# Transformer layer with two feed-forward blocks, paged attention and gated convolution

A Trainium2 kernel in Tile, and a series of changes to it. Each change is traced through the code, then its result is given.

`build` collects the layer as a list of `steps`, and `run_steps` walks them, loading weight tiles ahead into the eight `raw` slots of `rawp`. Each weight half is split on ScalarE and VectorE into `whi` and `wlo`, five slots each, and TensorE sums three products per activation row into PSUM banks tagged `mm`, `kt` or `va`. Evacuations and norms are issued directly or queued by `defer` and run a set number of chunks later. Activations stay in SBUF as `h`, with pools such as `f1`, `kt`, `tq`, `kq` and `vx` opened and closed around the phases that use them. Tile derives the semaphores, and `tc.keep_in_program_order` pins selected loads, splits and table loads.

## The inputs

The reference program's inputs, by name, type and shape:

~~~text
x_prompt: float32 [1, 256, 2048]
x_sample: float32 [8, 4, 2048]
p_prompt: float32 [1, 1, 256, 256]
p_sample: float32 [1, 8, 4, 256]
cache_k: float32 [1, 80, 128, 8, 128]
cache_v: float32 [1, 80, 128, 8, 128]
cache_logf: float32 [1, 80, 128, 8]
state_conv: float32 [1, 8, 2, 1024]
page_table: int32 [8, 8]
norm_ffn1: float32 [1, 2048]
w_ffn1_gate: float32 [1, 2048, 5632]
w_ffn1_up: float32 [1, 2048, 5632]
w_ffn1_down: float32 [1, 5632, 2048]
norm_mix: float32 [1, 2048]
w_in: float32 [1, 2048, 6152]
b_f: float32 [1, 8]
conv_w: float32 [1, 3, 1024]
norm_conv_out: float32 [1, 1024]
norm_attn_out: float32 [1, 1024]
w_out: float32 [1, 2048, 2048]
norm_ffn2: float32 [1, 2048]
w_ffn2_gate: float32 [1, 2048, 5632]
w_ffn2_up: float32 [1, 2048, 5632]
w_ffn2_down: float32 [1, 5632, 2048]
norm_ple: float32 [1, 2048]
w_ple_gate: float32 [1, 2048, 2048]
w_ple_proj: float32 [1, 256, 2048]
norm_final: float32 [2048]
~~~

## The kernel

This version passes the check below.

~~~python
from contextlib import ExitStack
import numpy as np
import concourse.bass as bass
import concourse.tile as tile
from concourse import mybir
F32 = mybir.dt.float32
F32R = mybir.dt.float32r
I32 = mybir.dt.int32
AF = mybir.ActivationFunctionType
ALU = mybir.AluOpType
AX = mybir.AxisListType
PSUM = bass.MemoryType.PSUM
DRAM = bass.MemoryType.DRAM
P = 128
D = 2048
KT = D // P
SEQ = 256
DB = 8
DT = 4
NS = DB * DT
NT = SEQ + NS
DFF = 5632
NH = 8
CB = 8
PAGES = 8
PLE = 256
EPS = 1e-6
SCALE = P ** -0.5
NEG = -1e30
UE = 2 + SEQ + DB * 6
RAW = 8
HALVES = 5
MANUAL = False
BANKS = dict(mm=3, kt=3, va=2)
KSTEP = 3
WEIGHTS = 4
VPAGES = 3
AHEAD = 12
WARM = 5
VSTEP = 2.7
GAINS = ("norm_ffn1", "norm_mix", "norm_ffn2", "norm_ple", "norm_final", "norm_conv_out", "norm_attn_out", "conv_w")
A_ROWS = dict(norm_ffn1=D, norm_mix=D, norm_ffn2=D, norm_ple=D, norm_final=D, norm_conv_out=CB * P, norm_attn_out=NH * P,
              conv_w=3 * CB * P)
CONST_COLS = {}
def constants():
    rows = np.arange(P)
    hc, b, half, t = rows // 32, rows % 32 // 8, rows % 8 // 4, rows % 4
    h = 4 * half + hc
    parts = []
    def put(name, a):
        a = np.asarray(a, np.float32)
        full = np.zeros((P, a.shape[1]), np.float32)
        full[: a.shape[0]] = a
        at = sum(x.shape[1] for x in parts)
        CONST_COLS[name] = (a.shape[0], at, at + a.shape[1])
        parts.append(full)
    put("ident", np.eye(P))
    put("ones", np.ones((P, 1)))
    put("mean", np.full((P, P), 1.0 / D))
    put("iota", rows[:, None])
    put("headmask", (rows % 8 // 4 * 4 + rows % 32 // 8)[:, None] == np.arange(NH)[None])
    put("tri", np.where(np.arange(P)[None] <= rows[:, None], 0.0, NEG))
    cb, ct = np.arange(NS) // DT, np.arange(NS) % DT
    for g in range(2):
        own = (cb[None] == (b + 4 * g)[:, None])
        put(f"newmask{g}", np.where(own & (ct[None] <= t[:, None]), 0.0, NEG))
        put(f"newself{g}", own & (ct[None] == t[:, None]))
    put("fold", rows[:, None] % 32 == np.arange(NH)[None])
    put("tri32", (cb[:, None] == cb[None]) & (ct[:, None] <= ct[None]))
    pb, pg = np.arange(64) // PAGES, np.arange(64) % PAGES
    put("tri64", (pb[:, None] == pb[None]) & (pg[:, None] < pg[None]))
    put("sel64", pb[:, None] == cb[None])
    put("headsel", np.arange(NH)[:, None] == h[None])
    return np.concatenate(parts, 1)
def build(nc, tc, ctx, A, O):
    def pool(name, bufs=1, to=ctx, **k):
        return to.enter_context(tc.tile_pool(name=name, bufs=bufs, reuse_waits="tile", **k))
    v, s, g, pe, sy = nc.vector, nc.scalar, nc.gpsimd, nc.tensor, nc.sync
    cst = pool("cst")
    xp = pool("xp")
    rawp = pool("rawp")
    wsp = pool("wsp", HALVES)
    drp = pool("drp", space=DRAM)
    ps = pool("ps", 1, space=PSUM)
    def bank(tag, bufs):
        return ps.tile([P, 512], F32, name=tag, tag=tag, bufs=bufs)
    def mmbank():
        return bank("mm", BANKS["mm"])
    spare = {"tags": ("kt",), "at": 0}
    def ktbank():
        names = [n for n in spare["tags"] for _ in range(BANKS[n])]
        spare["at"] += 1
        n = names[spare["at"] % len(names)]
        return bank(n, BANKS[n])
    cols = A["consts"].shape[1]
    C = cst.tile([P, cols], F32, name="consts")
    h = cst.tile([P, KT, NT], F32, name="h")
    def const(name):
        r, a, b = CONST_COLS[name]
        return C[:r, a:b]
    ident = const("ident")
    gT = cst.tile([P, 120], F32, name="gT")
    G = {}
    at = 0
    for name in GAINS:
        G[name] = at
        at += A_ROWS[name] // P
    def gain(name, k):
        a = G[name] + k
        return gT[:, a:a + 1]
    bf = cst.tile([NH, 1], F32, name="bf")
    wf = cst.tile([P, KT, NH], F32, name="wf")
    pidx = cst.tile([64, 1], I32, name="pidx")
    ptb = cst.tile([P, 64], I32, name="ptb")
    idx = cst.tile([P, 64], I32, name="idx")
    def small_loads():
        for to, src in ((bf, A["b_f"].rearrange("(h o) -> h o", o=1)),
                        (wf, A["w_in"][:, 6144:6152].rearrange("(k p) c -> p k c", p=P)),
                        (pidx, A["page_table"].rearrange("b (g o) -> (b g) o", o=1)),
                        (ptb, A["page_table"].rearrange("b g -> (b g)").partition_broadcast(P))):
            tc.keep_in_program_order(sy.dma_start(to, src))
        v.tensor_scalar(idx, ptb, float(P), const("iota"), ALU.mult, ALU.add)
    rs = cst.tile([P, NT], F32, name="rs")
    acc = cst.tile([P, NT], F32, name="acc")
    acc2 = cst.tile([P, NT], F32, name="acc2")
    ones = const("ones").to_broadcast([P, NT])
    ra = cst.tile([P, NT], F32, name="ra")
    eps = cst.tile([P, 1], F32, name="eps")
    v.memset(eps, EPS)
    def log_tables():
        tc.keep_in_program_order(s.preload_act_table_set("natural_log_exp_and_others"))
    def inv_rms(out, parts, width, load=True):
        b = ktbank()
        m = b[:, :NT]
        for i, x in enumerate(parts):
            pe.matmul(m, const("mean"), x, start=i == 0, stop=i == len(parts) - 1)
        if load:
            log_tables()
        c = float(D // width)
        s.activation(ra, m, AF.Ln, bias=eps, scale=c)
        s.activation(out, ra, AF.Exp, scale=-0.5)
        v.scalar_tensor_tensor(ra, out, -0.5 * c, out, ALU.mult, ALU.mult)
        v.scalar_tensor_tensor(ra, m, EPS / c, ra, ALU.add, ALU.mult)
        v.scalar_tensor_tensor(out, ra, 1.5, out, ALU.add, ALU.mult)
    def norm_scale(out, squares, width, chunks):
        defer(lambda: inv_rms(out, [squares], width), chunks)
    def split(hi, lo, x, gcol):
        return (s.activation(hi, x, AF.Copy, scale=gcol),
                v.scalar_tensor_tensor(lo, x, gcol, hi.bitcast(F32), ALU.mult, ALU.subtract))
    X = {}
    def new_x():
        X["hi"] = xp.tile([P, KT, NT], F32R, name="xh", tag="xh")
        X["lo"] = xp.tile([P, KT, NT], F32R, name="xl", tag="xl")
    def make_x(k, gname, work):
        split(X["hi"][:, k, :], X["lo"][:, k, :], h[:, k, :], gain(gname, k))
        squares(k, work)
    def squares(k, work, last_on_v=2, pin=False):
        if k == 0:
            i = s.activation(acc, h[:, k, :], AF.Square)
        else:
            sq = work.tile([P, NT], F32, name="sq", tag="sq", bufs=2)
            i = s.activation(sq, h[:, k, :], AF.Square)
            (v if k >= KT - last_on_v else g).tensor_tensor(acc, acc, sq, ALU.add)
        if pin:
            tc.keep_in_program_order(i)
    steps = []
    items = []
    state = dict(wslot=0, pages=0, through=False, ahead=RAW, loaded=0, split=0, used=0, halves_used=0, chunk=0, lead=HALVES)
    def load_upto(n):
        while state["loaded"] < min(n, len(items)):
            it = items[state["loaded"]]
            if it["kind"] == "p" and "vx" not in W:
                return
            if it["kind"] == "w":
                state["wslot"] = (state["wslot"] + 1) % (WEIGHTS if state["pages"] and not state["through"] else RAW)
                t = rawp.tile([P, it["nk"], 256], F32, name="wraw", tag=f"raw{state['wslot']}")
                src = it["src"].rearrange("(k p) c -> p k c", p=P)
                if state["loaded"] == 0:
                    tc.keep_in_program_order(sy.dma_start(t[:, :2], src[:, :2]))
                    d = sy.dma_start(t[:, 2:], src[:, 2:])
                else:
                    d = sy.dma_start(t, src)
                if state["used"] < 24:
                    tc.keep_in_program_order(d)
            elif it["kind"] == "k":
                t = W["kt"][0].tile([P, 4, NH, P], F32, name="KT", tag="KT", bufs=2)
                for i, r in enumerate(it["rows"]):
                    g.indirect_dma_start(out=t[:, i].rearrange("p h s -> p (h s)"), out_offset=None, in_=it["src"],
                                         in_offset=bass.IndirectOffsetOnAxis(ap=r, axis=0))
            else:
                t = page_tile()
                g.indirect_dma_start(out=t, out_offset=None, in_=it["src"],
                                     in_offset=bass.IndirectOffsetOnAxis(ap=it["rows"], axis=0))
            it["tile"] = t
            state["loaded"] += 1
    def page_tile():
        own = ([(rawp, f"raw{i}") for i in range(WEIGHTS, RAW)] + [(W["vx"][0], f"v{i}") for i in range(VPAGES)]
               + [(W["mix"][0], "wideb")])
        n = state["pages"]
        state["pages"] += 1
        p, tag = own[n] if n < len(own) - 1 else own[(n + 1) % len(own)]
        return p.tile([P, 9 * P] if tag == "wideb" else [P, NH * P], F32, name="page", tag=tag)[:, :NH * P]
    halves = []
    def split_upto(n):
        while state["split"] < min(n, len(halves)):
            it, j = halves[state["split"]]
            if "tile" not in it:
                return
            x = it["tile"][:, j:j + 2, :]
            hi = wsp.tile([P, 2, 256], F32R, name="whi", tag="whi")
            lo = wsp.tile([P, 2, 256], F32R, name="wlo", tag="wlo")
            s.activation(hi, x, AF.Copy)
            v.tensor_tensor(lo, x, hi.bitcast(F32), ALU.subtract)
            it["parts"][j] = (hi, lo)
            state["split"] += 1
    def weight(src, k0, nk, c0):
        return dict(kind="w", src=src[k0 * P:(k0 + nk) * P, c0:c0 + 256], nk=nk, parts={})
    def page(src, j):
        return dict(kind="p", src=src, rows=idx[:, j:j + 1])
    def pair(src, c0, kts, act, evac, k_of=lambda k: k, late=0, tag="mm"):
        st = {}
        out = []
        chunks = [kts[i:i + 4] for i in range(0, len(kts), 4)]
        for ci, ks in enumerate(chunks):
            it = weight(src, ks[0], len(ks), c0)
            def fn(ci=ci, ks=ks, it=it):
                if ci == 0:
                    st["ps"] = [bank(tag, BANKS[tag]) for _ in range(2)]
                last = ci == len(chunks) - 1
                split_upto(state["halves_used"] + state["lead"])
                state["chunk"] += 1
                for b in range(2):
                    o = st["ps"][b][:, :NT]
                    for j, k in enumerate(ks):
                        hi, lo = it["parts"][j // 2 * 2]
                        w = slice(b * P, b * P + P)
                        xh, xl = act(k_of(k))
                        f = ci == 0 and j == 0
                        l = last and j == len(ks) - 1
                        pe.matmul(o, hi[:, j % 2, w], xh, start=f, stop=False)
                        pe.matmul(o, hi[:, j % 2, w], xl, start=False, stop=False)
                        pe.matmul(o, lo[:, j % 2, w], xh, start=False, stop=l)
                    if b == 0:
                        run_deferred()
                    if last and late:
                        defer(lambda b=b, o=o: evac(b, o), late)
                    elif last:
                        evac(b, o)
                state["halves_used"] += len(ks) // 2
            out.append(([it], fn))
        return out
    def run_steps():
        for its, _ in steps:
            items.extend(its)
            for it in its:
                if it["kind"] == "w":
                    halves.extend((it, j) for j in range(0, it["nk"], 2))
        for its, fn in steps:
            load_upto(state["used"] + state["ahead"])
            fn()
            state["used"] += len(its)
    def do(fn):
        steps.append(([], fn))
    deferred = []
    def defer(fn, chunks=1):
        deferred.append((state["chunk"] + chunks, fn))
    def run_deferred(force=False):
        due = [d for d in deferred if force or d[0] <= state["chunk"]]
        for d in due:
            deferred.remove(d)
        for _, fn in due:
            fn()
    def xact(k):
        return X["hi"][:, k, :], X["lo"][:, k, :]
    def ffn(wg, wu, wd, nextgain, work):
        npairs = DFF // 256
        groups = [range(0, 3), range(3, 6)] + [range(p, p + 4) for p in range(6, npairs, 4)]
        H = {}
        for gi, grp in enumerate(groups):
            firstg = gi == 0 and nextgain == "norm_mix"
            def start():
                H["hi"] = work().tile([P, 8, NT], F32R, name="hh", tag="hh", bufs=2)
                H["lo"] = work().tile([P, 8, NT], F32R, name="hl", tag="hl", bufs=2)
            do(start)
            for pi, pr in enumerate(grp):
                sg = {}
                def gate(b, o, sg=sg):
                    w = work()
                    t = w.tile([P, NT], F32, name="tg", tag="tg", bufs=2)
                    v.tensor_tensor(t, o, rs, ALU.mult)
                    u = w.tile([P, NT], F32, name="sg", tag="sg", bufs=2)
                    s.activation(u, t, AF.Silu)
                    r = w.tile([P, NT], F32, name="sr", tag="sr", bufs=3)
                    g.tensor_tensor(r, u, rs, ALU.mult)
                    sg[b] = r
                def up(b, o, sg=sg, pi=pi):
                    t = work().tile([P, NT], F32, name="hd", tag="hd", bufs=2)
                    v.tensor_tensor(t, o, sg[b], ALU.mult)
                    k = 2 * pi + b
                    s.activation(H["hi"][:, k, :], t, AF.Copy)
                    v.tensor_tensor(H["lo"][:, k, :], t, H["hi"][:, k, :].bitcast(F32), ALU.subtract)
                lead = firstg and pi == 0
                gs = pair(wg, pr * 256, list(range(KT)), xact, gate, **(dict(late=5 if lead else 2, tag="va") if pr == 0 else {}))
                us = pair(wu, pr * 256, list(range(KT)), xact, up, **(dict(late=4, tag="kt") if lead else {}))
                steps.extend([x for gu in zip(gs, us) for x in gu] if lead else gs + us)
            k0 = grp[0] * 2
            nb = 2 * len(grp)
            lastg = gi == len(groups) - 1
            for ob in range(KT // 2):
                def down(b, o, ob=ob, lastg=lastg):
                    k = 2 * ob + b
                    v.scalar_tensor_tensor(h[:, k, :], o, 0.5, h[:, k, :], ALU.mult, ALU.add)
                    if lastg:
                        if k == 0:
                            new_x()
                        make_x(k, nextgain, work())
                steps.extend(pair(wd, ob * 256, list(range(k0, k0 + nb)),
                                  lambda k: (H["hi"][:, k, :], H["lo"][:, k, :]), down, k_of=lambda k, k0=k0: k - k0))
        do(lambda: norm_scale(rs, acc, D, 3))
    W = {}
    def opened(name, side="left"):
        st = ExitStack()
        W[name] = (pool(name, to=st, side=side), st)
    def closed(name):
        W.pop(name)[1].close()
    def x_load(a, b):
        tc.keep_in_program_order(sy.dma_start(h[:, a:b, :], A["x"][:, a:b, :]))
    def x_split(a, b):
        for k in range(a, b):
            for i in split(X["hi"][:, k, :], X["lo"][:, k, :], h[:, k, :], gain("norm_ffn1", k)):
                tc.keep_in_program_order(i)
    def x_squares(c):
        for k in range(4 * c, 4 * c + 4):
            squares(k, W["f1"][0], 8, True)
    new_x()
    do(lambda: opened("f1"))
    ffn(A["w_ffn1_gate"], A["w_ffn1_up"], A["w_ffn1_down"], "norm_mix", lambda: W["f1"][0])
    do(lambda: closed("f1"))
    def first(c):
        run = steps[2 + c][1]
        def fn():
            if c == 0:
                x_split(0, 2)
                split_upto(1)
                x_split(2, 4)
                state["lead"] = HALVES - 1
            if c == 1:
                x_split(4, 8)
                state["lead"] = HALVES
            if c in (2, 4):
                x_split(4 + 2 * c, 8 + 2 * c)
            run()
            if c >= 4:
                x_squares(c - 4)
            if c == 7:
                norm_scale(rs, acc, D, 2)
        steps[2 + c] = (steps[2 + c][0], fn)
    for c in range(8):
        first(c)
    steps.insert(200, ([], lambda: opened("kt", "right")))
    def later_loads():
        small_loads()
    steps.insert(44, ([], later_loads))
    s.dma_start(gT, A["gains"])
    log_tables()
    v.memset(acc, 0.0)
    idle = mmbank()
    for _ in range(WARM):
        pe.matmul(idle[:, :NT], acc[:, :P], acc, start=True, stop=True)
    for its, _ in steps[2:10]:
        items.extend(its)
    for c in range(4):
        x_load(4 * c, 4 * c + (2 if c == 0 else 4))
        load_upto(2 * c + 1)
        if c == 0:
            x_load(2, 4)
        load_upto(2 * c + 2)
    items.clear()
    tc.keep_in_program_order(sy.dma_start(C, A["consts"]))
    M = {}
    q, k_, za, zc = [None] * NH, [None] * NH, [None] * NH, [None] * CB
    def ttile(i, dt, name):
        return W["tq"][0].tile([P, NT], dt, name=name, tag=f"t{i}")
    FS = drp.tile([DB, NH, PAGES, P], F32, name="FS")
    FP = drp.tile([NH, SEQ], F32, name="FP")
    def fweights():
        wg = M["wf"] = W["fp"][0].tile([P, KT, 32], F32, name="wg")
        g.memset(wg, 0.0)
        v.tensor_tensor(wg[:, :, :NH], wf, gT[:, G["norm_mix"]:G["norm_mix"] + KT].unsqueeze(2).to_broadcast([P, KT, NH]), ALU.mult)
    def fgate():
        fb = mmbank()
        for k in range(KT):
            c = 32 * (k % 4)
            pe.matmul(fb[c:c + 32, :NT], M["wf"][:, k, :], h[:, k, :], start=k < 4, stop=k >= KT - 4, tile_position=(0, c))
        part = W["fp"][0].tile([P, NT], F32, name="fpart")
        s.activation(part, fb[:, :NT], AF.Copy)
        defer(lambda: flogs(part))
    def flogs(part):
        fp = W["fp"][0]
        fps = ktbank()
        pe.matmul(fps[:NH, :NT], const("fold"), part, start=True, stop=True)
        def t8(name):
            return fp.tile([NH, NT], F32, name=name)
        z, a, e, u, L, m = (t8(n) for n in ("fz", "fa", "fe", "fu", "fL", "fm"))
        v.tensor_tensor(z, fps[:NH, :NT], rs[:NH, :], ALU.mult)
        v.tensor_scalar(z, z, bf, None, ALU.add)
        v.scalar_tensor_tensor(a, z, -1.0, z, ALU.mult, ALU.max)
        s.activation(e, a, AF.Exp, scale=-1.0)
        v.tensor_scalar(u, e, 1.0, None, ALU.add)
        s.activation(L, u, AF.Ln)
        v.tensor_scalar(m, u, 1.0, None, ALU.subtract)
        v.tensor_tensor(e, e, m, ALU.subtract)
        v.reciprocal(u, u)
        v.tensor_tensor(e, e, u, ALU.mult)
        v.tensor_tensor(L, L, e, ALU.add)
        v.tensor_scalar(z, z, 0.0, None, ALU.min)
        lf = t8("lf")
        v.tensor_tensor(lf, z, L, ALU.subtract)
        FT = fp.tile([NH, SEQ], F32, name="FT")
        v.tensor_tensor_scan(FT, ones[:NH, :SEQ], lf[:, :SEQ], 0.0, ALU.mult, ALU.add)
        g.dma_start(FP, FT)
        g.dma_start(O["logfT"], lf)
        defer(lambda: f_natural(lf, FT), 4)
    def f_past():
        fp = W["fp"][0]
        lp = fp.tile([64, P, NH], F32, name="lp")
        g.indirect_dma_start(out=lp.rearrange("p t h -> p (t h)"), out_offset=None, in_=A["cache_logf"],
                             in_offset=bass.IndirectOffsetOnAxis(ap=pidx[:, 0:1], axis=0))
        cum = fp.tile([64, NH, P], F32, name="cum")
        for i in range(NH):
            v.tensor_tensor_scan(cum[:, i, :], ones[:64, :P], lp[:, :, i], 0.0, ALU.mult, ALU.add)
        tot = fp.tile([64, NH], F32, name="tot")
        v.tensor_copy(tot, cum[:, :, P - 1])
        M["tot"] = tot
        def prefix():
            pp = ktbank()
            pe.matmul(pp[:64, :NH], const("tri64"), tot, start=True, stop=True)
            pre = fp.tile([64, NH], F32, name="pre")
            v.tensor_copy(pre, pp[:64, :NH])
            for i in range(NH):
                v.tensor_scalar(cum[:, i, :], cum[:, i, :], pre[:, i:i + 1], None, ALU.add)
            for b in range(DB):
                g.dma_start(FS[b].rearrange("h g t -> g h t"), cum[b * PAGES:(b + 1) * PAGES])
        defer(prefix, 2)
    def f_natural(lf, FT):
        fp = W["fp"][0]
        np_ = ktbank()
        nat = cst.tile([P, 40], F32, name="nat")
        for j in range(2):
            pe.transpose(np_[:, 16 + j * NH:16 + j * NH + NH], FT[:, j * P:j * P + P], ident[:NH, :NH])
        pe.transpose(np_[:NS, 32:40], lf[:, SEQ:], ident[:NH, :NH])
        v.tensor_copy(nat[:, 16:32], np_[:, 16:32])
        v.tensor_copy(nat[:NS, 32:40], np_[:NS, 32:40])
        M["nat"] = nat
        def f_new():
            pn = ktbank()
            pe.matmul(pn[:NS, :NH], const("tri32"), nat[:NS, 32:40], start=True, stop=False)
            pe.matmul(pn[:NS, :NH], const("sel64"), M["tot"], start=False, stop=True)
            Fn = fp.tile([NS, NH], F32, name="Fn")
            v.tensor_copy(Fn, pn[:NS, :NH])
            defer(lambda: f_turn(Fn))
        def f_turn(Fn):
            pt = ktbank()
            pe.transpose(pt[:NH, :NS], Fn, ident[:NS, :NS])
            FnT = fp.tile([NH, NS], F32, name="FnT")
            v.tensor_copy(FnT, pt[:NH, :NS])
            defer(lambda: f_rows(FnT))
        def f_rows(FnT):
            px = ktbank()
            pe.matmul(px[:, :NS], const("headsel"), FnT, start=True, stop=True)
            Fx = fp.tile([P, NS], F32, name="Fx")
            v.tensor_copy(Fx, px[:, :NS])
            M["newbias"], M["Fq"] = [], []
            for gi in range(2):
                nb = cst.tile([P, NS], F32, name=f"nbias{gi}")
                v.tensor_tensor(nb, const(f"newmask{gi}"), Fx, ALU.subtract)
                d = fp.tile([P, NS], F32, name=f"fd{gi}")
                v.tensor_tensor(d, Fx, const(f"newself{gi}"), ALU.mult)
                fq = cst.tile([P, 1], F32, name=f"fq{gi}")
                v.tensor_reduce(fq, d, AX.X, ALU.add)
                M["newbias"].append(nb)
                M["Fq"].append(fq)
        defer(f_new)
    def qk_evac(dst, base, scale, name):
        def fn(i):
            def evac(b, o):
                hh = 2 * i + b
                t = ttile(base + hh, F32, name)
                if scale is None:
                    v.tensor_tensor(t, o, rs, ALU.mult)
                else:
                    v.scalar_tensor_tensor(t, o, scale, rs, ALU.mult, ALU.mult)
                dst[hh] = t
                if scale is None:
                    g.dma_start(O["kT"][hh], t)
            return evac
        return fn
    def natural(dst_prompt, dst_sample, src):
        t = ktbank()
        pe.transpose(t[:, 0:P], src[:, 0:P], ident)
        pe.transpose(t[:, P:2 * P], src[:, P:2 * P], ident)
        pe.transpose(t[:NS, 2 * P:3 * P], src[:, SEQ:], ident)
        v.tensor_copy(dst_prompt, t[:, :2 * P].rearrange("p (j c) -> p j c", c=P))
        v.tensor_copy(dst_sample, t[:NS, 2 * P:3 * P])
    def v_evac(i):
        def evac(b, o):
            hh = 2 * i + b
            t = W["cv"][0].tile([P, NT], F32, name="tB", tag="tB", bufs=3)
            v.tensor_tensor(t, o, rs, ALU.mult)
            def out():
                c = slice(hh * P, hh * P + P)
                r = NS * (hh // 4)
                natural(M["vn"][:, :, c], M["vs"][r:r + NS, hh % 4 * P:hh % 4 * P + P], t)
            defer(out)
        return evac
    def q_gather():
        kq = W["kq"][0]
        qs = M["qs"] = kq.tile([P, NH, NS], F32, name="qs")
        for hh in range(NH):
            v.tensor_copy(qs[:, hh, :], q[hh][:, SEQ:])
        M["strip"] = kq.tile([P, NH, 60], F32, name="strip")
        g.memset(M["strip"], 0.0)
        M["qn"] = []
        for gi in range(2):
            t = kq.tile([P, NH, 4, 2, DT], F32, name=f"qn{gi}")
            g.memset(t, 0.0)
            for hh in range(NH):
                v.tensor_copy(t[:, hh, :, hh // 4, :], qs[:, hh, 16 * gi:16 * gi + 16].rearrange("p (b t) -> p b t", t=DT))
            M["qn"].append(t.rearrange("p h b a t -> p h (b a t)"))
    def wide(pool_name, slot, name):
        return W[pool_name][0].tile([P, 9 * P], F32, name=name, tag=f"wide{slot}")
    def fb_load(gi):
        t = wide("mix", "ab"[gi], f"s{gi}")
        for c in range(4):
            off = FS.offset + (gi * 4 * NH + c) * PAGES * P
            g.dma_start(t[32 * c:32 * c + 32, :PAGES * P],
                        bass.AP(tensor=FS.tensor, offset=off,
                                ap=[[NH * PAGES * P, 4], [4 * PAGES * P, 2], [0, DT], [1, PAGES * P]]))
        M["s", gi] = t[:, :PAGES * P + NS]
        x = t[:, :PAGES * P]
        v.tensor_scalar(x, x, -1.0, M["Fq"][gi], ALU.mult, ALU.add)
    def k_scores(n):
        gi, pp, bb = n // 8, n // 4 % 2, n % 4
        seq = 4 * gi + bb
        it = dict(kind="k", src=A["cache_k"], rows=[idx[:, j:j + 1] for j in range(seq * PAGES + 4 * pp, seq * PAGES + 4 * pp + 4)])
        def fn():
            strip = M["strip"]
            v.tensor_copy(strip[:, :, 28:32], M["qs"][:, :, 4 * seq:4 * seq + 4])
            first, last = bb == 0, bb == 3
            if first:
                M["sb"] = bank("va", BANKS["va"])
            sb = M["sb"]
            for half in range(2):
                at = 28 - 8 * bb - 4 * half
                for c in range(4):
                    hh = 4 * half + c
                    pe.matmul(sb[32 * c:32 * c + 32, :], strip[:, hh, at:at + 32],
                              it["tile"][:, :, hh, :],
                              start=first and half == 0, stop=last and half == 1, tile_position=(0, 32 * c))
            if last:
                def add():
                    x = M["s", gi][:, pp * 512:pp * 512 + 512]
                    v.tensor_tensor(x, sb, x, ALU.add)
                defer(add, 0)
        return ([it], fn)
    def new_scores(gi):
        sc = ktbank()
        for half in range(2):
            for c in range(4):
                pe.matmul(sc[32 * c:32 * c + 32, :NS], M["qn"][gi][:, 4 * half + c, :], k_[4 * half + c][:, SEQ:],
                          start=half == 0, stop=half == 1, tile_position=(0, 32 * c))
        v.scalar_tensor_tensor(M["s", gi][:, PAGES * P:], sc[:, :NS], M["Fq"][gi], M["newbias"][gi], ALU.add, ALU.add)
    def softmax(gi):
        mx = W["mix"][0]
        x = M["s", gi]
        nm = mx.tile([P, 1], F32, name=f"nm{gi}")
        sm = mx.tile([P, 1], F32, name=f"sm{gi}")
        v.tensor_reduce(nm, x, AX.X, ALU.max, negate=True)
        s.activation(x, x, AF.Exp, bias=nm, accum_out=sm)
        ri = mx.tile([P, 1], F32, name=f"ri{gi}")
        v.reciprocal(ri, sm)
        v.tensor_scalar(x, x, ri, None, ALU.mult)
    def probs_t(gi):
        pt = wide(*(("vv", "c"), ("mix", "a"))[gi], f"PT{gi}")
        x = M["s", gi]
        for j in range(2):
            t = ktbank()
            for i in range(4):
                c = (4 * j + i) * P
                pe.transpose(t[:, i * P:i * P + P], x[:, c:c + P], ident)
            for b in range(4):
                v.tensor_copy(pt[:, j * 512:j * 512 + 512].rearrange("s (i b c x) -> s b i c x", i=4, b=4, c=4)[:, b],
                              t.rearrange("s (i c b x) -> s b i c x", i=4, c=4, b=4)[:, b])
        t = ktbank()
        pe.transpose(t[:NS, :P], x[:, PAGES * P:], ident)
        for e in range(2):
            for b in range(4):
                v.tensor_copy(pt[NS * e:NS * e + NS, 8 * P + 32 * b:8 * P + 32 * b + 32].rearrange("s (c x) -> s c x", x=8),
                              t[:NS, :P].rearrange("s (c b x) -> s b c x", c=4, b=4)[:, b])
        M["PT", gi] = pt
    def v_round(gi, r):
        its = [page(A["cache_v"], (4 * gi + b) * PAGES + r) for b in range(4)]
        def fn():
            if r == 0:
                M["va", gi] = [bank("va", BANKS["va"]) for _ in range(2)]
                M["pv", gi] = M["PT", gi].rearrange("s (r b x) -> s r b x", b=4, x=32)
            for e in range(2):
                for b in range(4):
                    pe.matmul(M["va", gi][e][32 * b:32 * b + 32, :], M["pv", gi][:, r, b],
                              its[b]["tile"][:, e * 512:e * 512 + 512], start=r == 0, stop=False, tile_position=(0, 32 * b))
            if r == PAGES - 1:
                if gi == 1:
                    state.update(through=True, wslot=WEIGHTS - 1)
                sample_out(gi)
        return (its, fn)
    def sample_out(gi):
        mx = W["vv"][0]
        for b in range(4):
            for e in range(2):
                rows = slice(NS * e, NS * e + NS)
                pe.matmul(M["va", gi][e][32 * b:32 * b + 32, :], M["pv", gi][rows, 8, b], M["vs"][rows], start=False, stop=True,
                          tile_position=(NS * e, 32 * b))
        o = mx.tile([P, P], F32, name="so", tag="so", bufs=2)
        for hh in range(NH):
            src = M["va", gi][hh // 4][:, hh % 4 * P:hh % 4 * P + P]
            m = const("headmask")[:, hh:hh + 1]
            if hh == 0:
                v.tensor_scalar(o, src, m, None, ALU.mult)
            else:
                v.scalar_tensor_tensor(o, src, m, o, ALU.mult, ALU.add)
        defer(lambda: sample_turn(gi, o), 2)
    def sample_turn(gi, o):
        mx = W["vv"][0]
        t = ktbank()
        pe.transpose(t[:, :P], o, ident)
        for half in range(2):
            v.tensor_copy(M["oS"][:, 4 * half:4 * half + 4, 16 * gi:16 * gi + 16].rearrange("p c (b t) -> p c b t", t=DT),
                          t[:, :P].rearrange("p (b c a t) -> p a c b t", c=4, a=2, t=DT)[:, half])
        if gi == 1:
            s.dma_start(O["v_prompt"].rearrange("(j p) c -> p j c", p=P), M["vn"])
            for e in range(2):
                s.dma_start(O["v_sample"][:, 512 * e:512 * e + 512], M["vs"][NS * e:NS * e + NS])
            for hh in range(NH):
                split(za[hh][0][:, SEQ:], za[hh][1][:, SEQ:], M["oS"][:, hh, :], gain("norm_attn_out", hh))
            sq = mx.tile([P, NH, NS], F32, name="sqS")
            s.activation(sq, M["oS"], AF.Square)
            v.tensor_reduce(acc[:, SEQ:], sq.rearrange("p h n -> p n h"), AX.X, ALU.add)
    def prompt_head(hh):
        w = W["vp"][0]
        for i in (0, 1) if hh == 0 else (hh + 1,):
            if i < NH:
                M["bk", i] = w.tile([P, SEQ], F32, name="bk", tag="bk", bufs=2)
                g.dma_start(M["bk", i], FP[i, :].partition_broadcast(P))
        bk = M.pop(("bk", hh))
        m = w.tile([P, 2, P], F32, name="pm", tag="pm", bufs=1)
        g.tensor_tensor(m[:, 0, :], const("tri"), bk[:, 0:P], ALU.subtract)
        g.tensor_tensor(m[:, 1, :], const("tri"), bk[:, P:], ALU.subtract)
        sp = ktbank()
        pe.matmul(sp[:, 0:P], q[hh][:, 0:P], k_[hh][:, 0:P], start=True, stop=True)
        pe.matmul(sp[:, P:3 * P], q[hh][:, P:SEQ], k_[hh][:, 0:SEQ], start=True, stop=True)
        za[hh] = (ttile(hh, F32R, f"zah{hh}"), ttile(8 + hh, F32R, f"zal{hh}"))
        x = w.tile([P, 3 * P], F32, name="px", tag="px", bufs=2)
        defer(lambda: prompt_soft(hh, bk, m, sp, x), 0)
        defer(lambda: prompt_turn(hh, x), 3)
    def prompt_soft(hh, bk, m, sp, x):
        w = W["vp"][0]
        f0, f1 = M["nat"][:, 16 + hh:17 + hh], M["nat"][:, 24 + hh:25 + hh]
        v.scalar_tensor_tensor(x[:, 0:P], sp[:, 0:P], f0, m[:, 0, :], ALU.add, ALU.add)
        v.scalar_tensor_tensor(x[:, P:2 * P], sp[:, P:2 * P], f1, bk[:, 0:P], ALU.add, ALU.subtract)
        v.scalar_tensor_tensor(x[:, 2 * P:], sp[:, 2 * P:3 * P], f1, m[:, 1, :], ALU.add, ALU.add)
        st = w.tile([P, 6], F32, name="pst", tag="pst", bufs=2)
        for j, c in enumerate((slice(0, P), slice(P, 3 * P))):
            v.tensor_reduce(st[:, j:j + 1], x[:, c], AX.X, ALU.max, negate=True)
            s.activation(x[:, c], x[:, c], AF.Exp, bias=st[:, j:j + 1], accum_out=st[:, 2 + j:3 + j])
        v.reciprocal(st[:, 4:6], st[:, 2:4])
        for j, c in enumerate((slice(0, P), slice(P, 3 * P))):
            v.tensor_scalar(x[:, c], x[:, c], st[:, 4 + j:5 + j], None, ALU.mult)
    def prompt_turn(hh, x):
        w = W["vp"][0]
        t = ktbank()
        for j in range(3):
            pe.transpose(t[:, j * P:j * P + P], x[:, j * P:j * P + P], ident)
        pT = w.tile([P, 3 * P], F32, name="pT", tag="pT", bufs=1)
        s.activation(pT, t[:, :3 * P], AF.Copy)
        defer(lambda: prompt_values(hh, pT))
    def prompt_values(hh, pT):
        w = W["vp"][0]
        o = ktbank()
        c = slice(hh * P, hh * P + P)
        pe.matmul(o[:, :SEQ], M["vn"][:, 0, c], pT[:, :SEQ], start=True, stop=False)
        pe.matmul(o[:, P:SEQ], M["vn"][:, 1, c], pT[:, SEQ:], start=False, stop=True)
        split(za[hh][0][:, :SEQ], za[hh][1][:, :SEQ], o[:, :SEQ], gain("norm_attn_out", hh))
        if hh == 0:
            s.activation(acc[:, :SEQ], o[:, :SEQ], AF.Square)
        else:
            sq = W["cv"][0].tile([P, NT], F32, name="sq", tag="sq", bufs=2)
            s.activation(sq[:, :SEQ], o[:, :SEQ], AF.Square)
            g.tensor_tensor(acc[:, :SEQ], acc[:, :SEQ], sq[:, :SEQ], ALU.add)
    def state_in():
        M["st"] = cst.tile([P, CB, DB, 2], F32, name="st")
        g.dma_start(M["st"].rearrange("p i b t -> p i (b t)"), A["state"])
    def conv_pair(i):
        u = {}
        def cevac(b, o):
            t = W["cv"][0].tile([P, NT], F32, name="tC", tag="tC", bufs=2)
            v.tensor_tensor(t, o, rs, ALU.mult)
            g.tensor_tensor(t, t, rs, ALU.mult)
            u["c", b] = t
        def hevac(b, o):
            w = W["cv"][0]
            i8 = 2 * i + b
            ue = w.tile([P, UE], F32, name="ue", tag="ue", bufs=2)
            us = ue[:, 2 + SEQ:].rearrange("p (b t) -> p b t", t=6)
            g.memset(ue[:, 0:2], 0.0)
            g.tensor_copy(us[:, :, 0:2], M["st"][:, i8])
            v.tensor_tensor(ue[:, 2:2 + SEQ], o[:, :SEQ], u["c", b][:, :SEQ], ALU.mult)
            v.tensor_tensor(us[:, :, 2:6], o[:, SEQ:].rearrange("p (b t) -> p b t", t=DT),
                            u["c", b][:, SEQ:].rearrange("p (b t) -> p b t", t=DT), ALU.mult)
            y = w.tile([P, UE - 2], F32, name="cy", tag="cy", bufs=2)
            s.activation(y, ue[:, 0:UE - 2], AF.Copy, scale=gain("conv_w", i8))
            v.scalar_tensor_tensor(y, ue[:, 1:UE - 1], gain("conv_w", 8 + i8), y, ALU.mult, ALU.add)
            v.scalar_tensor_tensor(y, ue[:, 2:UE], gain("conv_w", 16 + i8), y, ALU.mult, ALU.add)
            u["y", b] = y
            if i8 == 0:
                M["uc"] = w.tile([P, CB, 18], F32, name="uc", bufs=1)
            uc = M["uc"][:, i8]
            v.tensor_copy(uc[:, 0:2], ue[:, SEQ:SEQ + 2])
            v.tensor_copy(uc[:, 2:18].rearrange("p (b t) -> p b t", t=2), us[:, :, 4:6])
            if i8 == CB - 1:
                g.dma_start(O["convT"], M["uc"])
        def bevac(b, o):
            w = W["cv"][0]
            i8 = 2 * i + b
            t = w.tile([P, NT], F32, name="tB", tag="tB", bufs=3)
            v.tensor_tensor(t, o, rs, ALU.mult)
            y = u["y", b]
            e = v if i8 >= CB - 2 else g
            e.tensor_tensor(t[:, :SEQ], t[:, :SEQ], y[:, :SEQ], ALU.mult)
            ts_ = t[:, SEQ:].rearrange("p (b t) -> p b t", t=DT)
            yv = y[:, SEQ:SEQ + 48].rearrange("p (b t) -> p b t", t=6)
            e.tensor_tensor(ts_, ts_, yv[:, :, 2:6], ALU.mult)
            zc[i8] = tuple(W["zq"][0].tile([P, NT], F32R, name=f"zc{x}{i8}") for x in "hl")
            split(zc[i8][0], zc[i8][1], t, gain("norm_conv_out", i8))
            if i8 == 0:
                s.activation(acc2, t, AF.Square)
            else:
                sq = w.tile([P, NT], F32, name="sq", tag="sq", bufs=2)
                s.activation(sq, t, AF.Square)
                e.tensor_tensor(acc2, acc2, sq, ALU.add)
        ks = list(range(KT))
        return (pair(A["w_in"], 1024 + i * 256, ks, xact, cevac) + pair(A["w_in"], 2048 + i * 256, ks, xact, hevac)
                + pair(A["w_in"], i * 256, ks, xact, bevac))
    def mix_start():
        opened("tq")
        opened("fp")
        fweights()
    def kv_start():
        closed("fp")
        for n in ("zq", "mix", "cv"):
            opened(n)
        opened("kq", "right")
        q_gather()
        fb_load(0)
        fb_load(1)
    def v_start():
        for n in ("kq", "kt"):
            closed(n)
        opened("vv", "right")
        opened("vp", "right")
        opened("vx", "right")
        state["ahead"] = AHEAD
        vv = W["vv"][0]
        M["vn"] = vv.tile([P, 2, NH * P], F32, name="vn")
        M["vs"] = vv.tile([2 * NS, NH * P // 2], F32, name="vs")
        M["oS"] = vv.tile([P, NH, NS], F32, name="oS")
    def between(fill, marks):
        for i, f in enumerate(fill + [None]):
            for m in marks.get(i, []):
                steps.append(m if isinstance(m, tuple) else ([], m))
            if f is not None:
                steps.append(f)
    ks = list(range(KT))
    win = A["w_in"]
    do(mix_start)
    qe = qk_evac(q, 0, SCALE, "q")
    ke = qk_evac(k_, 8, None, "k")
    units = [k_scores(n) for n in range(16)]
    for i in range(4):
        steps.extend(pair(win, 3072 + i * 256, ks, xact, qe(i), **(dict(late=2, tag="va") if i == 0 else {})))
        if i < 2:
            steps.append((units[i][0], lambda: None))
        if i == 0:
            do(f_past)
            do(fgate)
        if i == 1:
            do(state_in)
    do(lambda: run_deferred(True))
    do(kv_start)
    fill, marks = [], {}
    def at(i, *fns):
        marks.setdefault(i, []).extend(fns)
    rsc = cst.tile([P, NT], F32, name="rsc")
    def out_conv(ob):
        def evac(b, o):
            k = 2 * ob + b
            t = W["cv"][0].tile([P, NT], F32, name="tB", tag="tB", bufs=3)
            v.tensor_tensor(t, o, rsc, ALU.mult)
            g.tensor_tensor(h[:, k, :], h[:, k, :], t, ALU.add)
        return evac
    def out_attn(ob):
        def evac(b, o):
            k = 2 * ob + b
            w = W["cv"][0]
            t = w.tile([P, NT], F32, name="tB", tag="tB", bufs=3)
            v.tensor_tensor(t, o, rs, ALU.mult)
            v.tensor_tensor(h[:, k, :], h[:, k, :], t, ALU.add)
            if k == 0:
                new_x()
            make_x(k, "norm_ffn2", w)
        return evac
    for i in range(4):
        fill += pair(win, 4096 + i * 256, ks, xact, ke(i))
    for i in range(CB // 2):
        if i == 3:
            for j in range(4):
                fill += pair(win, 5120 + j * 256, ks, xact, v_evac(j))
        fill += conv_pair(i)
    for ob in range(KT // 2):
        fill += pair(A["w_out"], ob * 256, list(range(8)), lambda k: zc[k], out_conv(ob), late=1 if ob == 0 else 0)
    for n in range(16):
        at(1 + KSTEP * n, units[n] if n > 1 else units[n][1])
    at(20, lambda: new_scores(0))
    at(21, lambda: new_scores(1))
    at(27, lambda: softmax(0))
    at(49, lambda: softmax(1))
    at(48, v_start)
    at(50, lambda: probs_t(0))
    at(52, lambda: probs_t(1))
    for r in range(2 * PAGES):
        at(int(51 + VSTEP * r), v_round(r // PAGES, r % PAGES))
    for hh in range(NH):
        at(int(69 + 2.5 * hh), lambda hh=hh: prompt_head(hh))
    at(80, lambda: norm_scale(rsc, acc2, CB * P, 2))
    at(94, lambda: norm_scale(rs, acc, CB * P, 1))
    between(fill, marks)
    for ob in range(KT // 2):
        steps.extend(pair(A["w_out"], ob * 256, list(range(8, 16)), lambda k: za[k - 8], out_attn(ob)))
    def mix_end():
        norm_scale(rs, acc, D, 3)
        state["ahead"] = RAW
        for n in ("vx", "vp", "vv", "cv", "mix", "zq", "tq"):
            closed(n)
        opened("f2")
    do(mix_end)
    ffn(A["w_ffn2_gate"], A["w_ffn2_up"], A["w_ffn2_down"], "norm_ple", lambda: W["f2"][0])
    E = {}
    def ple_start():
        closed("f2")
        opened("pl")
        w = W["pl"][0]
        pa = w.tile([P, 2, NT], F32, name="pa")
        g.dma_start(pa, A["p"])
        E["hi"] = w.tile([P, 2, NT], F32R, name="ph")
        E["lo"] = w.tile([P, 2, NT], F32R, name="plo")
        for k in range(2):
            s.activation(E["hi"][:, k, :], pa[:, k, :], AF.Copy)
            v.tensor_tensor(E["lo"][:, k, :], pa[:, k, :], E["hi"][:, k, :].bitcast(F32), ALU.subtract)
    def ple_pair(i):
        sg = {}
        def gate(b, o):
            w = W["pl"][0]
            t = w.tile([P, NT], F32, name="tg", tag="tg", bufs=2)
            v.tensor_tensor(t, o, rs, ALU.mult)
            u = w.tile([P, NT], F32, name="sg", tag="sg", bufs=3)
            s.activation(u, t, AF.Sigmoid)
            if i == KT // 2 - 1 and b == 1:
                log_tables()
            sg[b] = u
        def proj(b, o):
            k = 2 * i + b
            w = W["pl"][0]
            v.tensor_tensor(sg[b], o, sg[b], ALU.mult)
            v.tensor_tensor(h[:, k, :], h[:, k, :], sg[b], ALU.add)
            if k < KT - 2:
                squares(k, w)
            else:
                E["sq", k] = w.tile([P, NT], F32, name=f"sq{k}")
                s.activation(E["sq", k], h[:, k, :], AF.Square)
            if k < KT - 2:
                s.activation(h[:, k, :], h[:, k, :], AF.Copy, scale=gain("norm_final", k))
        return (pair(A["w_ple_gate"], i * 256, ks, xact, gate, **(dict(late=1, tag="va") if i == 0 else {}))
                + pair(A["w_ple_proj"], i * 256, [0, 1], lambda k: (E["hi"][:, k, :], E["lo"][:, k, :]), proj))
    do(ple_start)
    for i in range(KT // 2):
        steps.extend(ple_pair(i))
    def finish():
        inv_rms(rs, [acc, E["sq", KT - 2], E["sq", KT - 1]], D, False)
        for k in (KT - 2, KT - 1):
            s.activation(h[:, k, :], h[:, k, :], AF.Copy, scale=gain("norm_final", k))
        ends = (0, 1, 2, 4, 7, 10, 13, 15, 16)
        for i, (a, b) in enumerate(zip(ends, ends[1:])):
            c = slice(a, b)
            v.tensor_tensor(h[:, c], h[:, c], rs.unsqueeze(1).to_broadcast([P, b - a, NT]), ALU.mult)
            (sy, s)[i % 2].dma_start(O["yT"][:, c], h[:, c])
        closed("pl")
    do(finish)
    with (tc.manual_schedule(engines={mybir.EngineType.PE}) if MANUAL else ExitStack()):
        run_steps()
_INS = {
    "x_prompt": (SEQ, D), "x_sample": (NS, D), "p_prompt": (SEQ, PLE), "p_sample": (NS, PLE),
    "cache_k": (-1, NH * P), "cache_v": (-1, NH * P), "cache_logf": (-1, P * NH), "state_conv": (DB * 2, CB * P),
    "page_table": (DB, PAGES), "norm_ffn1": (D,), "w_ffn1_gate": (D, DFF), "w_ffn1_up": (D, DFF),
    "w_ffn1_down": (DFF, D), "norm_mix": (D,), "w_in": (D, 6152), "b_f": (NH,), "conv_w": (3 * CB * P,),
    "norm_conv_out": (CB * P,), "norm_attn_out": (NH * P,), "w_out": (D, D), "norm_ffn2": (D,),
    "w_ffn2_gate": (D, DFF), "w_ffn2_up": (D, DFF), "w_ffn2_down": (DFF, D), "norm_ple": (D,),
    "w_ple_gate": (D, D), "w_ple_proj": (PLE, D), "norm_final": (D,),
}
_OUTS = [
    ("yT", (P, KT, NT)), ("kT", (NH, P, NT)), ("v_prompt", (SEQ, NH * P)), ("logfT", (NH, NT)), ("convT", (P, CB, 18)),
    ("v_sample", (NS, NH * P)),
]
def results(yT, kT, v_prompt, logfT, convT, v_sample):
    y = yT.transpose(2, 1, 0).reshape(NT, D)
    k = kT.transpose(2, 0, 1)
    c = convT.transpose(2, 1, 0).reshape(18, CB * P)
    f = logfT.T
    return tuple(np.ascontiguousarray(a).reshape(shape) for a, shape in (
        (y[:SEQ], (1, SEQ, D)), (y[SEQ:], (DB, DT, D)), (k[:SEQ], (1, 1, SEQ, NH, P)), (v_prompt, (1, 1, SEQ, NH, P)),
        (f[:SEQ], (1, 1, SEQ, NH)), (c[:2], (1, 1, 2, CB * P)), (k[SEQ:], (1, DB, DT, NH, P)),
        (v_sample, (1, DB, DT, NH, P)), (f[SEQ:], (1, DB, DT, NH)), (c[2:], (1, DB, 2, CB * P))))
def by_feature(a):
    return np.ascontiguousarray(a.reshape(a.shape[0], -1, P).transpose(2, 1, 0))
def kernel(**inputs):
    import concourse.bacc as _bacc
    import concourse.tile as _tile
    from concourse import mybir as _mybir
    from concourse.bass_utils import run_bass_kernel_spmd as _run
    nc = _bacc.Bacc("TRN2", target_bir_lowering=False, num_devices=1, dynamic_dma_scratch_size=8192)
    arrays, A, O = {}, {}, {}
    host = {n: np.ascontiguousarray(np.asarray(inputs[n]).reshape(shape)) for n, shape in _INS.items()}
    host["consts"] = constants()
    host["cache_k"] = np.ascontiguousarray(host["cache_k"].reshape(-1, P, NH, P).transpose(0, 3, 2, 1)).reshape(-1, NH * P)
    host["x"] = by_feature(np.concatenate([host.pop("x_prompt"), host.pop("x_sample")]))
    host["p"] = by_feature(np.concatenate([host.pop("p_prompt"), host.pop("p_sample")]))
    host["state"] = by_feature(host.pop("state_conv"))
    host["gains"] = np.ascontiguousarray(np.concatenate([host.pop(n) for n in GAINS]).reshape(-1, P).T)
    for name, a in host.items():
        arrays[f"in_{name}_dram"] = a
        A[name] = nc.dram_tensor(f"in_{name}_dram", a.shape, _mybir.dt.from_np(a.dtype), kind="ExternalInput").ap()
    for i, (name, shape) in enumerate(_OUTS):
        O[name] = nc.dram_tensor(f"out_{i}_dram", shape, F32, kind="ExternalOutput").ap()
    with _tile.TileContext(nc) as tc, ExitStack() as ctx:
        build(nc, tc, ctx, A, O)
    r = _run(nc, [arrays], core_ids=[0])
    return results(*(r.results[0][f"out_{i}_dram"].reshape(shape) for i, (_, shape) in enumerate(_OUTS)))
~~~

## The check

Each version is built for the chip and then run in the instruction-level simulator with its race detector on. The run must end, and the outputs must be finite and agree with the reference within bounds. A version can fail by a data race (a PSUM bank conflict among them), a semaphore race, a deadlock, NaN or inf, wrong values, a read of memory that it has not written, or a refusal by the build. The simulator fills memory that was never written with NaN and refuses most reads of bytes that still belong to an earlier tile. Tile gives a tile its slot at its first write; tiles of one tag take their slots in the order in which the code first writes them, while other ready work may be reordered; a deadlock over slots is found when the kernel is built.

## Change 1, to the kernel above

~~~diff
--- before.py
+++ after.py
@@ -36,10 +36,10 @@
 WEIGHTS = 4
 VPAGES = 3
 AHEAD = 12
-WARM = 5
+WARM = 4
 VSTEP = 2.7
-GAINS = ("norm_ffn1", "norm_mix", "norm_ffn2", "norm_ple", "norm_final", "norm_conv_out", "norm_attn_out", "conv_w")
-A_ROWS = dict(norm_ffn1=D, norm_mix=D, norm_ffn2=D, norm_ple=D, norm_final=D, norm_conv_out=CB * P, norm_attn_out=NH * P,
+GAINS = ("norm_mix", "norm_ffn2", "norm_ple", "norm_final", "norm_conv_out", "norm_attn_out", "conv_w")
+A_ROWS = dict(norm_mix=D, norm_ffn2=D, norm_ple=D, norm_final=D, norm_conv_out=CB * P, norm_attn_out=NH * P,
               conv_w=3 * CB * P)
 CONST_COLS = {}
 def constants():
@@ -94,18 +94,21 @@
         return bank(n, BANKS[n])
     cols = A["consts"].shape[1]
     C = cst.tile([P, cols], F32, name="consts")
-    h = cst.tile([P, KT, NT], F32, name="h")
+    hx = cst.tile([P, KT + KT * NT], F32, name="h")
+    h = hx[:, KT:].rearrange("p (k n) -> p k n", n=NT)
     def const(name):
         r, a, b = CONST_COLS[name]
         return C[:r, a:b]
     ident = const("ident")
-    gT = cst.tile([P, 120], F32, name="gT")
+    gT = cst.tile([P, 104], F32, name="gT")
     G = {}
     at = 0
     for name in GAINS:
         G[name] = at
         at += A_ROWS[name] // P
     def gain(name, k):
+        if name == "norm_ffn1":
+            return hx[:, k:k + 1]
         a = G[name] + k
         return gT[:, a:a + 1]
     bf = cst.tile([NH, 1], F32, name="bf")
@@ -166,7 +169,7 @@
     steps = []
     items = []
     state = dict(wslot=0, pages=0, through=False, ahead=RAW, loaded=0, split=0, used=0, halves_used=0, chunk=0, lead=HALVES)
-    def load_upto(n):
+    def load_upto(n, parts=None):
         while state["loaded"] < min(n, len(items)):
             it = items[state["loaded"]]
             if it["kind"] == "p" and "vx" not in W:
@@ -175,13 +178,12 @@
                 state["wslot"] = (state["wslot"] + 1) % (WEIGHTS if state["pages"] and not state["through"] else RAW)
                 t = rawp.tile([P, it["nk"], 256], F32, name="wraw", tag=f"raw{state['wslot']}")
                 src = it["src"].rearrange("(k p) c -> p k c", p=P)
-                if state["loaded"] == 0:
-                    tc.keep_in_program_order(sy.dma_start(t[:, :2], src[:, :2]))
-                    d = sy.dma_start(t[:, 2:], src[:, 2:])
+                if parts is not None:
+                    parts.extend((t[:, a:a + 2], src[:, a:a + 2]) for a in (0, 2))
                 else:
                     d = sy.dma_start(t, src)
-                if state["used"] < 24:
-                    tc.keep_in_program_order(d)
+                    if state["used"] < 24:
+                        tc.keep_in_program_order(d)
             elif it["kind"] == "k":
                 t = W["kt"][0].tile([P, 4, NH, P], F32, name="KT", tag="KT", bufs=2)
                 for i, r in enumerate(it["rows"]):
@@ -209,8 +211,10 @@
             x = it["tile"][:, j:j + 2, :]
             hi = wsp.tile([P, 2, 256], F32R, name="whi", tag="whi")
             lo = wsp.tile([P, 2, 256], F32R, name="wlo", tag="wlo")
-            s.activation(hi, x, AF.Copy)
-            v.tensor_tensor(lo, x, hi.bitcast(F32), ALU.subtract)
+            both = (s.activation(hi, x, AF.Copy), v.tensor_tensor(lo, x, hi.bitcast(F32), ALU.subtract))
+            if state["split"] < 10:
+                for i in both:
+                    tc.keep_in_program_order(i)
             it["parts"][j] = (hi, lo)
             state["split"] += 1
     def weight(src, k0, nk, c0):
@@ -324,7 +328,8 @@
     def closed(name):
         W.pop(name)[1].close()
     def x_load(a, b):
-        tc.keep_in_program_order(sy.dma_start(h[:, a:b, :], A["x"][:, a:b, :]))
+        c = slice(KT + a * NT if a else 0, KT + b * NT)
+        tc.keep_in_program_order(sy.dma_start(hx[:, c], A["x"][:, c]))
     def x_split(a, b):
         for k in range(a, b):
             for i in split(X["hi"][:, k, :], X["lo"][:, k, :], h[:, k, :], gain("norm_ffn1", k)):
@@ -336,19 +341,19 @@
     do(lambda: opened("f1"))
     ffn(A["w_ffn1_gate"], A["w_ffn1_up"], A["w_ffn1_down"], "norm_mix", lambda: W["f1"][0])
     do(lambda: closed("f1"))
+    FIRST = [((0, 1), (1, 1), (2, 2), (3, 3)), ((None, 4), (4, 5), (5, 5)), ((6, 6), (7, 7)),
+             ((None, 8), (8, 9), (9, 9), (10, 10), (11, 10))]
     def first(c):
         run = steps[2 + c][1]
         def fn():
-            if c == 0:
-                x_split(0, 2)
-                split_upto(1)
-                x_split(2, 4)
-                state["lead"] = HALVES - 1
-            if c == 1:
-                x_split(4, 8)
-                state["lead"] = HALVES
-            if c in (2, 4):
-                x_split(4 + 2 * c, 8 + 2 * c)
+            if c < 4:
+                state["lead"] = 3 if c < 3 else HALVES
+                for k, n in FIRST[c]:
+                    if k is not None:
+                        x_split(k, k + 1)
+                    split_upto(n)
+            if c == 4:
+                x_split(12, 16)
             run()
             if c >= 4:
                 x_squares(c - 4)
@@ -361,21 +366,22 @@
     def later_loads():
         small_loads()
     steps.insert(44, ([], later_loads))
-    s.dma_start(gT, A["gains"])
-    log_tables()
     v.memset(acc, 0.0)
     idle = mmbank()
     for _ in range(WARM):
         pe.matmul(idle[:, :NT], acc[:, :P], acc, start=True, stop=True)
     for its, _ in steps[2:10]:
         items.extend(its)
-    for c in range(4):
-        x_load(4 * c, 4 * c + (2 if c == 0 else 4))
-        load_upto(2 * c + 1)
-        if c == 0:
-            x_load(2, 4)
-        load_upto(2 * c + 2)
+    halves_in = []
+    load_upto(8, halves_in)
+    for i, (a, b) in enumerate(halves_in):
+        if i % 4 < 2:
+            k = i // 4 * 4 + 2 * (i % 4)
+            x_load(k, k + 2)
+        tc.keep_in_program_order((s if i < 2 else sy).dma_start(a, b))
+    log_tables()
     items.clear()
+    tc.keep_in_program_order(sy.dma_start(gT, A["gains"]))
     tc.keep_in_program_order(sy.dma_start(C, A["consts"]))
     M = {}
     q, k_, za, zc = [None] * NH, [None] * NH, [None] * NH, [None] * CB
@@ -940,7 +946,8 @@
     host = {n: np.ascontiguousarray(np.asarray(inputs[n]).reshape(shape)) for n, shape in _INS.items()}
     host["consts"] = constants()
     host["cache_k"] = np.ascontiguousarray(host["cache_k"].reshape(-1, P, NH, P).transpose(0, 3, 2, 1)).reshape(-1, NH * P)
-    host["x"] = by_feature(np.concatenate([host.pop("x_prompt"), host.pop("x_sample")]))
+    x = by_feature(np.concatenate([host.pop("x_prompt"), host.pop("x_sample")]))
+    host["x"] = np.concatenate([host.pop("norm_ffn1").reshape(-1, P).T, x.reshape(P, -1)], 1)
     host["p"] = by_feature(np.concatenate([host.pop("p_prompt"), host.pop("p_sample")]))
     host["state"] = by_feature(host.pop("state_conv"))
     host["gains"] = np.ascontiguousarray(np.concatenate([host.pop(n) for n in GAINS]).reshape(-1, P).T)
~~~

The change puts the `norm_ffn1` gains in front of `x` in `hx`, reorders the opening loads into half-tile DMAs, and drives the first splits from the `FIRST` table in pinned order. Two things are to be checked: whether the `FIRST` schedule splits every weight half and `X` row before its matmuls within the `HALVES` slots, and whether the `x_load` slices cover every column of `hx`, gains included.

`FIRST[0]` splits rows 0 to 3 and halves 0 to 2; the first gate chunk uses rows 0 to 3 and halves 0 and 1. `FIRST[1]` adds rows 4 and 5 and halves 3 and 4 before the up chunk that uses halves 2 and 3. `FIRST[2]` adds rows 6 and 7 and halves 5 and 6 before the chunk on rows 4 to 7 and halves 4 and 5. `FIRST[3]` adds rows 8 to 11 and halves 7 to 9, `run` adds half 10, and `x_split(12, 16)` at `c == 4` precedes row 12's use at `c == 6`.

Half n reuses the slot of half n − 5. Halves 5 and 6 wait for chunk 0, 7 and 8 for chunk 1, 9 and 10 for chunk 2. Each chunk stands earlier in the code, so five slots suffice.

`halves_in` holds 16 entries, and `i % 4 < 2` picks k = 0, 2, … 14. `x_load(0, 2)` covers columns 0 to 591, the 16 gains included. Seven loads of 576 columns follow and end at 16 + 16 · 288 = 4624, the width of `hx`.

Verdict: it passes the check.

Result: the version passed the check.

## Change 2, on top of change 1

~~~diff
--- before.py
+++ after.py
@@ -221,7 +221,7 @@
         return dict(kind="w", src=src[k0 * P:(k0 + nk) * P, c0:c0 + 256], nk=nk, parts={})
     def page(src, j):
         return dict(kind="p", src=src, rows=idx[:, j:j + 1])
-    def pair(src, c0, kts, act, evac, k_of=lambda k: k, late=0, tag="mm"):
+    def pair(src, c0, kts, act, evac, k_of=lambda k: k, late=0, tag="mm", rows_first=False):
         st = {}
         out = []
         chunks = [kts[i:i + 4] for i in range(0, len(kts), 4)]
@@ -233,17 +233,19 @@
                 last = ci == len(chunks) - 1
                 split_upto(state["halves_used"] + state["lead"])
                 state["chunk"] += 1
-                for b in range(2):
+                order = [(b, j) for b in range(2) for j in range(len(ks))]
+                for b, j in sorted(order, key=lambda x: x[1]) if rows_first else order:
                     o = st["ps"][b][:, :NT]
-                    for j, k in enumerate(ks):
-                        hi, lo = it["parts"][j // 2 * 2]
-                        w = slice(b * P, b * P + P)
-                        xh, xl = act(k_of(k))
-                        f = ci == 0 and j == 0
-                        l = last and j == len(ks) - 1
-                        pe.matmul(o, hi[:, j % 2, w], xh, start=f, stop=False)
-                        pe.matmul(o, hi[:, j % 2, w], xl, start=False, stop=False)
-                        pe.matmul(o, lo[:, j % 2, w], xh, start=False, stop=l)
+                    hi, lo = it["parts"][j // 2 * 2]
+                    w = slice(b * P, b * P + P)
+                    xh, xl = act(k_of(ks[j]))
+                    f = ci == 0 and j == 0
+                    l = last and j == len(ks) - 1
+                    pe.matmul(o, hi[:, j % 2, w], xh, start=f, stop=False)
+                    pe.matmul(o, hi[:, j % 2, w], xl, start=False, stop=False)
+                    pe.matmul(o, lo[:, j % 2, w], xh, start=False, stop=l)
+                    if j < len(ks) - 1:
+                        continue
                     if b == 0:
                         run_deferred()
                     if last and late:
@@ -304,8 +306,8 @@
                     s.activation(H["hi"][:, k, :], t, AF.Copy)
                     v.tensor_tensor(H["lo"][:, k, :], t, H["hi"][:, k, :].bitcast(F32), ALU.subtract)
                 lead = firstg and pi == 0
-                gs = pair(wg, pr * 256, list(range(KT)), xact, gate, **(dict(late=5 if lead else 2, tag="va") if pr == 0 else {}))
-                us = pair(wu, pr * 256, list(range(KT)), xact, up, **(dict(late=4, tag="kt") if lead else {}))
+                gs = pair(wg, pr * 256, list(range(KT)), xact, gate, **(dict(late=5 if lead else 2, tag="va", rows_first=lead) if pr == 0 else {}))
+                us = pair(wu, pr * 256, list(range(KT)), xact, up, **(dict(late=4, tag="kt", rows_first=True) if lead else {}))
                 steps.extend([x for gu in zip(gs, us) for x in gu] if lead else gs + us)
             k0 = grp[0] * 2
             nb = 2 * len(grp)
~~~

The change gives `pair` a `rows_first` option, set for the first gate and up pairs, that alternates between the two output banks at each row `j`. Two things are to be checked: whether each bank in `st["ps"]` gets `start` on only its first matmul and `stop` on only its last, and whether `run_deferred` and each bank's `evac` come once, after that bank's last row in the chunk.

`st["ps"]` holds two `[P, 512]` F32 tiles, each 2 KiB per partition, one bank. The stable sort gives (0, 0), (1, 0), (0, 1), (1, 1) and so on. `f` holds only for `ci == 0` and `j == 0`, on the first of three products, and `l` only on the third product of the last row. Each bank sees 4 · 4 · 3 = 48 matmuls in unchanged relative order, with one `start` and one `stop`. The Trainium skill's page "PSUM — Partial Sum Buffer" confines the clearing by a group's first matmul to the bank it writes. Bank 1's `start` therefore leaves bank 0's sum alone.

`if j < len(ks) - 1:` continues past rows 0 to 2, so the tail runs at (0, 3) and (1, 3). `run_deferred` runs once, at (0, 3), after bank 0's twelve matmuls. In the last chunk each bank defers its own `evac` there. The gate's falls due at 7 + 5 = 12 and the up's at 8 + 4 = 12. The list keeps gate before up, and `rs` is computed at 8 + 2 = 10.

Verdict: it passes the check.

Result: the version passed the check.

## Change 3, on top of change 2

~~~diff
--- before.py
+++ after.py
@@ -178,12 +178,13 @@
                 state["wslot"] = (state["wslot"] + 1) % (WEIGHTS if state["pages"] and not state["through"] else RAW)
                 t = rawp.tile([P, it["nk"], 256], F32, name="wraw", tag=f"raw{state['wslot']}")
                 src = it["src"].rearrange("(k p) c -> p k c", p=P)
-                if parts is not None:
-                    parts.extend((t[:, a:a + 2], src[:, a:a + 2]) for a in (0, 2))
+                if state["loaded"] == 0:
+                    tc.keep_in_program_order(sy.dma_start(t[:, :2], src[:, :2]))
+                    d = sy.dma_start(t[:, 2:], src[:, 2:])
                 else:
                     d = sy.dma_start(t, src)
-                    if state["used"] < 24:
-                        tc.keep_in_program_order(d)
+                if state["used"] < 24:
+                    tc.keep_in_program_order(d)
             elif it["kind"] == "k":
                 t = W["kt"][0].tile([P, 4, NH, P], F32, name="KT", tag="KT", bufs=2)
                 for i, r in enumerate(it["rows"]):
@@ -211,10 +212,8 @@
             x = it["tile"][:, j:j + 2, :]
             hi = wsp.tile([P, 2, 256], F32R, name="whi", tag="whi")
             lo = wsp.tile([P, 2, 256], F32R, name="wlo", tag="wlo")
-            both = (s.activation(hi, x, AF.Copy), v.tensor_tensor(lo, x, hi.bitcast(F32), ALU.subtract))
-            if state["split"] < 10:
-                for i in both:
-                    tc.keep_in_program_order(i)
+            s.activation(hi, x, AF.Copy)
+            v.tensor_tensor(lo, x, hi.bitcast(F32), ALU.subtract)
             it["parts"][j] = (hi, lo)
             state["split"] += 1
     def weight(src, k0, nk, c0):
~~~

The change makes `load_upto` issue every weight DMA itself, the first in two pieces, instead of appending to `parts`, and removes the pins from `split_upto`. Two things are to be checked: whether the unpinned splits take their `whi` and `wlo` slots without a circular wait against the pinned `x_split`, and whether the loop over `halves_in` issues an `x_load` for every part of `hx` that is read.

`x_split` writes `X["hi"]` and `X["lo"]`, tiles of `xp`, and takes no slot of `wsp`. Halves 0 to 4 fill the five `whi` and five `wlo` slots. Half 5 reuses the slot of half 0, which the matmuls of step `c == 0` read. Those need rows 0 to 3 and halves 0 and 1, all written earlier in the code. For its slot, each later half likewise waits only on an earlier chunk, so dropping the pins makes no circle.

`load_upto(8, halves_in)` now issues the eight weight tiles itself, the first as two DMAs, and its body no longer touches `parts`. `halves_in` therefore stays `[]`. The calls of `x_load` stand inside `for i, (a, b) in enumerate(halves_in):`, whose body runs zero times, so zero of eight loads are issued and `hx` keeps its 4624 columns unwritten.

The first step runs `x_split(0, 1)`. Its activation reads `h[:, 0, :]`, columns 16 to 303 of `hx`, with `hx[:, 0:1]` as scale. `down` writes `h` only later. The first split of `X` thus reads memory that was never written.

Verdict: it reads memory that it has not written, or goes out of bounds.

Result: the version read memory that it had not written, or went out of bounds.

~~~text
RuntimeError: Attempt to read data for sbuf tensor h_73 (id: 7) accessed memory that's uninitialized
~~~
